# A change to a kernel

A Trainium2 kernel in Tile. Each change is traced through the code before it is run; then its result is given, and at the end why.

## The inputs

From the reference program:

~~~python
D_MODEL = 2048
BATCH = 1
SEQ = 256
DEPTH = 1
D_FF = 5632
FFN_RES_SCALE = 0.5
FOURIER_WIDTH = D_MODEL // 2
FOURIER_GROUPS = 4
FOURIER_GROUP_DIM = FOURIER_WIDTH // FOURIER_GROUPS
LRU_WIDTH = D_MODEL // 2
LRU_HEADS = 8
LRU_HEAD_DIM = LRU_WIDTH // LRU_HEADS
LRU_C = 8.0
N_DIRECTIONS = 2
CONV_WIDTH = 4
CONV_PAD_LEFT = 2
CONV_PAD_RIGHT = CONV_WIDTH - 1 - CONV_PAD_LEFT
N_BRANCHES = 2
IN_WIDTH = FOURIER_WIDTH + 2 * LRU_WIDTH + N_BRANCHES * D_MODEL
RMS_EPS = 1e-6
kernel_name = 'hybrid_fnet_rglru_macaron_encoder'
_drawn_inputs = setup_inputs
def setup_inputs(seed: int = 0) -> dict:
    key = jax.random.key(seed)
    ks = jax.random.split(key, 24)
    L, D, F = DEPTH, D_MODEL, D_FF
    H, Hd = LRU_HEADS, LRU_HEAD_DIM
    def nrm(k, shape, fan_in):
        return jax.random.normal(k, shape, jnp.float32) * (fan_in ** -0.5)
    def gain(k, shape):
        return 1.0 + 0.01 * jax.random.normal(k, shape, jnp.float32)
    def bias(k, shape):
        return 0.01 * jax.random.normal(k, shape, jnp.float32)
    a_c = jax.random.uniform(ks[14], (L, N_DIRECTIONS, H, Hd), jnp.float32, 0.9, 0.999)
    s_lam = a_c ** (1.0 / LRU_C)
    lru_lambda = jnp.log(s_lam) - jnp.log1p(-s_lam)
    return {
        'x': jax.random.normal(ks[0], (BATCH, SEQ, D), jnp.float32),
        'ffn1_norm': gain(ks[1], (L, D)),
        'ffn1_w_gate': nrm(ks[2], (L, D, F), D),
        'ffn1_w_up': nrm(ks[3], (L, D, F), D),
        'ffn1_w_down': nrm(ks[4], (L, F, D), F),
        'mix_norm': gain(ks[5], (L, D)),
        'w_in': nrm(ks[6], (L, D, IN_WIDTH), D),
        'b_gates': bias(ks[7], (L, N_BRANCHES, D)),
        'conv_w': nrm(ks[8], (L, CONV_WIDTH, LRU_WIDTH), CONV_WIDTH),
        'conv_b': bias(ks[9], (L, LRU_WIDTH)),
        'lru_wa': nrm(ks[10], (L, N_DIRECTIONS, H, Hd, Hd), Hd),
        'lru_ba': bias(ks[11], (L, N_DIRECTIONS, H, Hd)),
        'lru_wx': nrm(ks[12], (L, N_DIRECTIONS, H, Hd, Hd), Hd),
        'lru_bx': bias(ks[13], (L, N_DIRECTIONS, H, Hd)),
        'lru_lambda': lru_lambda,
        'proj_a': nrm(ks[15], (L, FOURIER_WIDTH, D), FOURIER_WIDTH),
        'proj_b': nrm(ks[16], (L, LRU_WIDTH, D), LRU_WIDTH),
        'w_out': nrm(ks[17], (L, D, D), D),
        'ffn2_norm': gain(ks[18], (L, D)),
        'ffn2_w_gate': nrm(ks[19], (L, D, F), D),
        'ffn2_w_up': nrm(ks[20], (L, D, F), D),
        'ffn2_w_down': nrm(ks[21], (L, F, D), F),
        'final_norm': gain(ks[22], (D,)),
    }
def setup_inputs(seed=0):
    import zlib
    import numpy as np
    out = dict(_drawn_inputs(seed))
    spreads = {}
    factors = {'ffn1_norm': 8.0,
     'mix_norm': 23.437,
     'b_gates': 46.238,
     'lru_ba': 64.0,
     'lru_bx': 53.038,
     'ffn2_norm': 63.893,
     'final_norm': 32.016,
     'conv_b': 8.0}
    for name, (base, spread) in spreads.items():
        noise = np.random.default_rng([zlib.crc32(name.encode()), seed]).standard_normal(out[name].shape)
        drawn = base * np.exp(spread * noise) if base else spread * noise
        out[name] = __import__('jax').numpy.asarray(drawn.astype(out[name].dtype))
    for name, factor in factors.items():
        out[name] = (out[name] * factor).astype(out[name].dtype)
    return out
~~~

## The kernel

This version passes the check below.

~~~python
from contextlib import ExitStack
import concourse.bass as bass
import concourse.tile as tile
from concourse import mybir
from concourse._compat import with_exitstack
F32 = mybir.dt.float32
F32R = mybir.dt.float32r
AF = mybir.ActivationFunctionType
ALU = mybir.AluOpType
P = 128
T = 256
D = 2048
F = 5632
KD = D // P
KF = F // P
NH = 8
EPS = 1e-6
CH = 16
PC = 8
WARM = 10
X_AFTER = {1: 4, 2: 8, 4: 12}
HT = 130
NB = F // 512
SPLIT = [0] + [3, 4] * 5
GROUPS_DN = [(2, 4)] + [(1, KF)] * (KD // 2 - 2)
def pair_order(s):
    rest, seven = list(range(s, 8)), list(range(s))
    out = [rest.pop(0)]
    while rest or seven:
        if len(rest) > len(seven) + 1 or not seven:
            out.append(rest.pop(0))
        else:
            out.append(seven.pop(0))
            if rest:
                out.append(rest.pop(0))
    return out
C_G1, C_GM, C_G2, C_GF = 0, 16, 32, 48
C_BG = 64
C_CW = 96
C_CB = 128
C_BA = 136
C_BX = 152
C_LAM = 168
NPAR = 184
@with_exitstack
def encoder_kernel(ctx: ExitStack, tc, xT, par, tab, gu1, dn1, win, gates_w, proj, wout, gu2, dn2, eye, outT):
    nc = tc.nc
    ACT, DVE, PE, SP = nc.scalar, nc.vector, nc.tensor, nc.sync
    no_sync = mybir.DependencyInfo(mybir.DependencyClass.NoSync, mybir.DependencyReason.DATA)
    def traced():
        return nc.cur_bb.bb.instructions
    def keep_order(start):
        last = {}
        for i in traced()[start:]:
            if i.engine in last:
                tc.add_manual_dep(i, last[i.engine].name, no_sync, reason="the program's order")
            last[i.engine] = i
    const = ctx.enter_context(tc.tile_pool(name="const", bufs=1))
    wraw = ctx.enter_context(tc.tile_pool(name="wraw", bufs=3))
    unit = ctx.enter_context(tc.tile_pool(name="unit", bufs=35))
    wspl = ctx.enter_context(tc.tile_pool(name="wspl", bufs=8))
    work = ctx.enter_context(tc.tile_pool(name="work", bufs=2))
    psum = ctx.enter_context(tc.tile_pool(name="psum", bufs=4, space=bass.MemoryType.PSUM))
    dram = ctx.enter_context(tc.tile_pool(name="dram", bufs=1, space=bass.MemoryType.DRAM))
    pr = const.tile([P, NPAR], F32, name="pr")
    ones = const.tile([P, P], F32, name="ones")
    DVE.memset(ones, 1.0)
    sp8 = const.tile([P, 16], F32, name="sp8")
    nsp8 = const.tile([P, 16], F32, name="nsp8")
    ACT.copy(sp8, ones[:, 0:16])
    ident = const.tile([P, P], F32, name="ident")
    def unit_tile(dt, shape=(P, 2, 512), name="u"):
        return unit.tile(list(shape), dt, tag="u", name=name)
    class Residual:
        def __init__(self):
            self.new()
        def new(self):
            self.tiles = [unit_tile(F32, (P, 4, T), name="x") for _ in range(KD // 4)]
        def __getitem__(self, key):
            p, k, t = key
            if isinstance(k, int):
                return self.tiles[k // 4][p, k % 4, t]
            assert k.start // 4 == (k.stop - 1) // 4
            return self.tiles[k.start // 4][p, k.start % 4:k.start % 4 + k.stop - k.start, t]
        def put(self, to):
            for i, t in enumerate(self.tiles):
                SP.dma_start(to[:, 4 * i:4 * i + 4, :], t)
        def get(self, src):
            self.new()
            for i, t in enumerate(self.tiles):
                SP.dma_start(t, src[:, 4 * i:4 * i + 4, :])
    x = Residual()
    def new_ps():
        return psum.tile([P, 2, 512], F32, tag="ps", name="ps")
    def col(c):
        return pr[:, c:c + 1]
    warm = new_ps()
    for i in range(WARM):
        PE.matmul(warm[:, 0, 0:P], lhsT=ones, rhs=ones, start=True, stop=True)
    streams = [("gu1", gu1), ("dn1", dn1), ("win", win), ("gates", gates_w), ("proj", proj), ("wout", wout),
               ("gu2", gu2), ("dn2", dn2)]
    chunks, items, first_item = [], [], {}
    for nm, ap in streams:
        first_item[nm] = len(items)
        for c in range(ap.shape[0]):
            if nm in ("gu1", "gu2"):
                blk, n = divmod(c, 8)
                seven = pair_order(SPLIT[blk])[n] < SPLIT[blk]
                items.append((len(chunks), "seven" if seven else "eight" if SPLIT[blk] else "plain"))
            else:
                items += [(len(chunks), h) for h in range(CH // PC)]
            chunks.append(ap[c])
    raws, pieces = {}, {}
    st = {"load": 0, "prep": 0}
    def load_upto(c):
        while st["load"] <= min(c, len(chunks) - 1):
            r = wraw.tile([P, CH * P], F32, tag="raw", name="raw")
            if st["load"] == 0:
                SP.dma_start(pr[:, 0:C_BG], par[:, 0:C_BG])
                SP.dma_start(x[:, 0:2, :], xT[:, 0:2, :])
                SP.dma_start(r[:, 0:4 * P], chunks[0][:, 0:4 * P])
                SP.dma_start(x[:, 2:4, :], xT[:, 2:4, :])
                SP.dma_start(r[:, 4 * P:8 * P], chunks[0][:, 4 * P:8 * P])
                SP.dma_start(r[:, 8 * P:16 * P], chunks[0][:, 8 * P:16 * P])
            elif st["load"] <= 4:
                c = st["load"]
                half = CH * P // 2
                SP.dma_start(r[:, 0:half], chunks[c][:, 0:half])
                SP.dma_start(r[:, half:], chunks[c][:, half:])
                if c in X_AFTER:
                    k = X_AFTER[c]
                    SP.dma_start(x[:, k:k + 4, :], xT[:, k:k + 4, :])
                if c == 4:
                    SP.dma_start(pr[:, C_BG:], par[:, C_BG:])
            else:
                SP.dma_start(r, chunks[st["load"]])
            raws[st["load"]] = r
            st["load"] += 1
    def hi_lo(src, cuts=((0, 2),), pool=None):
        hi, lo = ((pool or wspl).tile([P, 2, 512], F32R, tag="u" if pool else "w", name=n) for n in ("whi", "wlo"))
        for a, b in cuts:
            ACT.copy(hi[:, a:b, :], src[:, a:b, :])
            DVE.tensor_tensor(lo[:, a:b, :], src[:, a:b, :], hi[:, a:b, :].bitcast(F32), ALU.subtract)
        return hi, lo
    def prep_eight(r, first, pool=None):
        out = {}
        for i, names in ((0, ("B12", "B11")), (2, ("B21", "B22"))):
            hi, lo = hi_lo(r[:, i:i + 2, :], ((0, 1), (1, 2)) if first and i == 0 else ((0, 2),), pool)
            for k, n in enumerate(names):
                out[n] = (hi[:, k, :], lo[:, k, :])
        return out
    def prep_seven(r, out):
        b13, b22, t24h, t13h = (unit_tile(F32R, name=n) for n in ("bh", "b22", "t24h", "t13h"))
        t13, t24 = unit_tile(F32, name="t13"), unit_tile(F32, name="t24")
        ACT.copy(b13, r[:, 1:3, :])
        ACT.copy(b22[:, 0, :], r[:, 3, :])
        DVE.tensor_tensor(t13, r[:, 0:4:3, :], r[:, 1::-1, :], ALU.subtract)
        DVE.tensor_tensor(t24[:, 0, :], r[:, 3, :], t13[:, 0, :], ALU.subtract)
        DVE.tensor_tensor(t24[:, 1, :], r[:, 2, :], t24[:, 0, :], ALU.subtract)
        out["B22"] = (b22[:, 0, :], b22[:, 1, :])
        def rest():
            ACT.copy(t24h, t24)
            ACT.copy(t13h, t13)
            DVE.tensor_tensor(b22[:, 1, :], r[:, 3, :], b22[:, 0, :].bitcast(F32), ALU.subtract)
            for names, src, hi in ((("B11", "B21"), r[:, 1:3, :], b13), (("T2", "T4"), t24, t24h), (("T1", "T3"), t13, t13h)):
                lo = unit_tile(F32R, name="lo")
                DVE.tensor_tensor(lo, src, hi.bitcast(F32), ALU.subtract)
                for k, n in enumerate(names):
                    out[n] = (hi[:, k, :], lo[:, k, :])
        return rest
    def prep_upto(q, between=None):
        while st["prep"] <= min(q, len(items) - 1):
            i = st["prep"]
            c, kind = items[i]
            load_upto(c + 2)
            r = raws[c].rearrange("p (s w) -> p s w", s=4)
            if kind == "seven":
                pieces[i] = {}
                rest = prep_seven(r, pieces[i])
                if between is not None:
                    between()
                rest()
            elif kind in ("eight", "plain"):
                pieces[i] = prep_eight(r, i == 0, unit if kind == "plain" and c % 2 else None)
            else:
                hi, lo = hi_lo(r[:, 2 * kind:2 * kind + 2, :])
                pieces[i] = tuple(z.rearrange("p a w -> p (a w)") for z in (hi, lo))
            st["prep"] += 1
            if st["prep"] == len(items) or items[st["prep"]][0] != c:
                del raws[c]
    LOOK = 2
    def run_stream(nm, ops, tile0=0, hooks={}):
        base = first_item[nm] + tile0 // PC
        for q0 in range(0, len(ops), PC):
            q = base + q0 // PC
            prep_upto(q + LOOK)
            hooks.get(q0 // PC, lambda: None)()
            hi, lo = pieces.pop(q)
            group = ops[q0:q0 + PC]
            for t, (o, mv, first, last, done, wide) in enumerate(group):
                w = hi[:, t * P:(t + 1) * P]
                if wide:
                    PE.matmul(o[:, 0:512], lhsT=w, rhs=mv(0, 512), start=first, stop=False)
                else:
                    PE.matmul(o[:, 0:256], lhsT=w, rhs=mv(0, 256), start=first, stop=False)
                    PE.matmul(o[:, 0:256], lhsT=w, rhs=mv(256, 512), start=False, stop=False)
            for t, (o, mv, first, last, done, wide) in enumerate(group):
                PE.matmul(o[:, 0:256], lhsT=lo[:, t * P:(t + 1) * P], rhs=mv(0, 256), start=False, stop=last)
            for op in group:
                if op[4] is not None:
                    op[4]()
    class Pair:
        def __init__(self):
            self.ps = None
        def side(self, i):
            def get():
                if self.ps is None:
                    self.ps = new_ps()
                return self.ps[:, i, :]
            return get
    class Lazy:
        def __init__(self, get):
            self.get, self.v = get, None
        def __getitem__(self, k):
            if self.v is None:
                self.v = self.get()
            return self.v[k]
    def pair_ops(jobs, cut=None, wide=True, each=False):
        n = len(jobs[0][0])
        cut = cut or n
        sides = []
        for m0, m1, done in jobs:
            pair = Pair()
            for i, movs in enumerate((m0, m1)):
                if each:
                    pair = Pair()
                    last = lambda done=done, pair=pair, i=i: done(pair.ps, i)
                else:
                    last = (lambda done=done, pair=pair: done(pair.ps)) if i else None
                sides.append((Lazy(pair.side(i)), movs, last))
        ops = []
        for k0 in range(0, n, cut):
            for o, movs, done in sides:
                for k in range(k0, k0 + cut):
                    ops.append((o, movs[k], k == 0, k == n - 1, done if k == n - 1 else None, wide))
        return ops
    def mov(tile_, i):
        return lambda a, b: tile_[:, i, a:b]
    def gather(ps, scale=None, name="t"):
        s = work.tile([P, 2, T], F32, tag="s", name="s")
        ACT.copy(s, ps[:, :, 256:512])
        t = work.tile([P, 2, T], F32, tag="t", name=name, bufs=3)
        DVE.tensor_tensor(t, ps[:, :, 0:256], s, ALU.add)
        return t
    def times_r(out, t, R):
        DVE.tensor_tensor(out, t, R.unsqueeze(1).to_broadcast([P, 2, T]), ALU.mult)
    def split_to(src, hi, lo):
        ACT.copy(hi, src)
        DVE.tensor_tensor(lo, src, hi.bitcast(F32), ALU.subtract)
    def gain_split(j, cg, mt):
        for i in range(2):
            k = 2 * j + i
            ACT.activation(mt[:, i, 0:256], x[:, k, :], AF.Copy, scale=col(cg + k))
            DVE.scalar_tensor_tensor(mt[:, i, 256:512], x[:, k, :], col(cg + k),
                                     mt[:, i, 0:256].bitcast(F32), ALU.mult, ALU.subtract)
    def sq_acc(j, acc):
        sq = acc if j == 0 else work.tile([P, 2, T], F32, tag="sq", name="sq")
        ACT.activation(sq, x[:, 2 * j:2 * j + 2, :], AF.Square)
        if j:
            DVE.tensor_tensor(acc, acc, sq, ALU.add)
    def rms_scale(acc):
        ps = new_ps()
        for i in range(2):
            PE.matmul(ps[:, 0, 0:256], lhsT=ones, rhs=acc[:, i, :], start=i == 0, stop=i == 1)
        ss = work.tile([P, 2, T], F32, tag="s", name="ss")
        ms, sd = ss[:, 0, :], ss[:, 1, :]
        DVE.tensor_scalar(ms, ps[:, 0, 0:256], 1.0 / D, EPS, ALU.mult, ALU.add)
        ACT.activation(sd, ms, AF.Sqrt)
        ye = work.tile([P, 2, T], F32, tag="t", name="ye", bufs=3)
        y, e = ye[:, 0, :], ye[:, 1, :]
        DVE.reciprocal(y, sd)
        DVE.tensor_tensor(e, ms, y, ALU.mult)
        DVE.tensor_tensor(e, e, y, ALU.mult)
        DVE.tensor_scalar(e, e, -0.5, 1.5, ALU.mult, ALU.add)
        R = work.tile([P, T], F32, tag="R", name="R")
        DVE.tensor_tensor(R, y, e, ALU.mult)
        return R
    def new_acc():
        return work.tile([P, 2, T], F32, tag="acc", name="acc")
    BANKS = ("P3", "P2", "P4", "X", "P1", "P6", "P5", "P7")
    EIGHT = [("P3", "A11", "B12"), ("P3", "A12", "B22"), ("P2", "A11", "B11"), ("P2", "A12", "B21"),
             ("P4", "A21", "B11"), ("P4", "A22", "B21"), ("X", "A21", "B12"), ("X", "A22", "B22")]
    SEVEN = [("P3", "S4", "B22"), ("P2", "A12", "B21"), ("P4", "A22", "T4"), ("P1", "A11", "B11"), ("P6", "S2", "T2"),
             ("P5", "S1", "T1"), ("P7", "S3", "T3")]
    def act_part(norm, p, name):
        i = int(name[1:])
        if name[0] == "S":
            t = norm.sm[p]
            return tuple(t[:, z, P * (i - 1):P * i] for z in range(2))
        row, k = i // 10 - 1, i % 10 - 1
        t = norm.m[p]
        return tuple(t[:, k, 256 * z + P * row:256 * z + P * (row + 1)] for z in range(2))
    def gate_up(nm, norm, hooks, gd, cols_at):
        base = first_item[nm]
        pb = [new_ps() for _ in range(4)]
        bank = {n: pb[i // 2][:, i % 2, :] for i, n in enumerate(BANKS)}
        late, ready, EARLY = [], [], 4
        def combine(b, n):
            g = late[0](n)
            if n == 4:
                late.pop(0)
                ready.append((b, g))
        def block(b):
            R = norm.cols
            a, d, g = (unit_tile(F32, name=n) for n in ("ga", "gd", "gb"))
            if SPLIT[b] == 0:
                def evict(n):
                    ACT.copy((a if n in ("P2", "P4") else d)[:, int(n in ("P4", "X")), :], bank[n])
                def rest(step):
                    if step < 2:
                        ACT.activation(a[:, step, :], a[:, step, :], AF.Silu, scale=norm.cols[:, step:step + 1])
                    if step > 2:
                        i = step - 3
                        DVE.scalar_tensor_tensor(g[:, i, :], d[:, i, :], norm.cols[:, i:i + 1], a[:, i, :], ALU.mult, ALU.mult)
                    return g
                return evict, rest
            c = unit_tile(F32, name="gc")
            xt = work.tile([P, 2 * T], F32, tag="s", name="xt")
            to = {"X": xt, "P3": d[:, 1, :], "P2": a[:, 0, :], "P1": g[:, 0, :], "P4": d[:, 0, :], "P6": a[:, 1, :],
                  "P5": c[:, 1, :], "P7": c[:, 0, :]}
            def evict(n):
                ACT.copy(to[n], bank[n])
            def add_to(o, t):
                nc.gpsimd.dma_start(o, t, accum_op=ALU.add)
            def both(t):
                return t.to_broadcast([P, 2, 512])
            def rest(step):
                if step == 0:
                    DVE.tensor_tensor(a, a, both(g[:, 0:1, :]), ALU.add)
                    DVE.tensor_tensor(xt, xt, c[:, 1, :], ALU.add)
                    DVE.tensor_tensor(c, c, both(a[:, 1:2, :]), ALU.add)
                elif step == 1:
                    add_to(d, c)
                    add_to(xt, c[:, 0, :])
                elif step == 2:
                    ACT.activation(a[:, 0, :], a[:, 0, :], AF.Silu, scale=R[:, 0:1])
                elif step == 3:
                    ACT.activation(d[:, 0, :], d[:, 0, :], AF.Silu, scale=R[:, 1:2])
                    DVE.scalar_tensor_tensor(g[:, 0, :], d[:, 1, :], R[:, 0:1], a[:, 0, :], ALU.mult, ALU.mult)
                else:
                    DVE.scalar_tensor_tensor(g[:, 1, :], xt, R[:, 1:2], d[:, 0, :], ALU.mult, ALU.mult)
                return g
            return evict, rest
        def turn(b, g):
            o = pb[3]
            for j in range(4):
                for h in range(2):
                    PE.transpose(o[:, j // 2, 256 * (j % 2) + P * h:256 * (j % 2) + P * (h + 1)],
                                        g[:, h, P * j:P * (j + 1)], ident)
            gt = unit_tile(F32, name="gt")
            ACT.copy(gt, o)
            ACT.dma_start(gd[b], gt)
        for b in range(NB):
            s = SPLIT[b]
            order = pair_order(s)
            todo = []
            for n, p in enumerate(order):
                prods = SEVEN if p < s else EIGHT
                if b == 0 and n == 0:
                    prods = sorted(prods, key=lambda z: z[1] in ("A12", "A22"))
                todo.append([(o, p, x, y) for o, x, y in prods])
            flat = [z[0] for w in todo for z in w]
            left = {o: flat.count(o) for o in set(flat)}
            begun, gone, out = set(), set(), []
            for n, w in enumerate(todo):
                q = base + 8 * b + n
                prep_upto(q + 1)
                hooks.get(8 * b + n, lambda: None)()
                if 8 * b + n == cols_at:
                    norm.columns(pb[2])
                parts = pieces.pop(q)
                for i, (o, p, x, y) in enumerate(w):
                    if b > 1 and n == 1 and i == 3:
                        turn(*ready.pop(0))
                    (xh, xl), (yh, yl) = act_part(norm, p, x), parts[y]
                    left[o] -= 1
                    for k, (lhs, rhs) in enumerate(((xh, yh), (xh, yl), (xl, yh))):
                        PE.matmul(bank[o], lhsT=lhs, rhs=rhs, start=o not in begun, stop=left[o] == 0 and k == 2)
                        begun.add(o)
                full = [o for i in range(0, 8, 2) for o in BANKS[i:i + 2] if o in left and left[o] == 0 and o not in gone
                        and all(left.get(z, 0) == 0 for z in BANKS[i:i + 2])]
                gone.update(full)
                if full and not out:
                    out.extend(block(b))
                    late.append(out[1])
                def empty(k):
                    for o in full[:k]:
                        out[0](o)
                    del full[:k]
                prep_upto(q + LOOK, lambda: empty(EARLY))
                empty(8)
                if b and n < 5:
                    combine(b - 1, n)
        return lambda n: combine(NB - 1, n), lambda: turn(*ready.pop(0))
    def ffn(gu_nm, dn_nm, norm, after, cols_at, hooks={}, last=None, dn_hooks={}):
        start = len(traced())
        gd = [dram.tile([P, 2, 512], F32, name=f"{dn_nm}_{b}") for b in range(NB)]
        G, raw_g = [], []
        def load_g(b):
            if b < NB:
                t = unit_tile(F32, name="gf")
                SP.dma_start(t, gd[b])
                raw_g.append(t)
        def split_g(b):
            if b < NB:
                for i in range(2):
                    G.append(unit_tile(F32R, name="G"))
                    split_to(raw_g[b][:, i, :].rearrange("p (a t) -> p a t", a=2), G[-1][:, :, 0:256], G[-1][:, :, 256:512])
        hooks = dict(hooks) | {8 * NB - 4: lambda: load_g(0), 8 * NB - 3: lambda: load_g(1), 8 * NB - 1: lambda: split_g(0)}
        combine, turn = gate_up(gu_nm, norm, hooks, gd, cols_at)
        def ahead(t):
            def run():
                if t < 5:
                    combine(t)
                if t in (1, 5):
                    turn()
                load_g(t + 2)
                split_g(t + 1)
            return run
        dn_hooks = dict(dn_hooks) | {2 * t: ahead(t) for t in range(NB)}
        movs = [(lambda a, b, k=k: G[k // 2][:, k % 2, a:b]) for k in range(KF)]
        jobs = []
        for j in range(KD // 2):
            def done(ps, j=j):
                residual(ps, j, 0.5)
                after(j)
            jobs.append((movs, movs, done))
        def last_done(ps, i):
            k = KD - 2 + i
            DVE.scalar_tensor_tensor(x[:, k, :], ps[:, i, 0:256], 0.5, x[:, k, :], ALU.mult, ALU.add)
            last(i)
        ops, j = [], 0
        for n, cut in GROUPS_DN:
            if last and j == KD // 2 - 1:
                ops += pair_ops([(movs, movs, last_done)], wide=False, each=True)
            else:
                ops += pair_ops(jobs[j:j + n], cut)
            j += n
        run_stream(dn_nm, ops, 0, dn_hooks)
        keep_order(start)
    def residual(ps, j, scale):
        xs = x[:, 2 * j:2 * j + 2, :]
        s = work.tile([P, 2, T], F32, tag="s", name="s")
        ACT.activation(s, ps[:, :, 256:512], AF.Copy, scale=scale)
        DVE.tensor_tensor(s, s, xs, ALU.add)
        DVE.scalar_tensor_tensor(xs, ps[:, :, 0:256], scale, s, ALU.mult, ALU.add)
    def root_columns(tot, y):
        ms, e = (work.tile([P, 2], F32, tag=n, name=n, bufs=1) for n in ("sm1", "sm3"))
        DVE.tensor_scalar(ms, tot[:, 0:2, 0], 1.0 / D, EPS, ALU.mult, ALU.add)
        ACT.activation(y, ms, AF.Sqrt)
        DVE.reciprocal(y, y)
        DVE.tensor_tensor(e, y, y, ALU.mult)
        DVE.scalar_tensor_tensor(e, e, -0.5, ms, ALU.mult, ALU.mult)
        DVE.scalar_tensor_tensor(y, e, 1.5, y, ALU.add, ALU.mult)
    class Norm:
        def __init__(self, cg):
            self.cg, self.m, self.R, self.acc, self.sm, self.cols = cg, [], None, None, {}, None
        def moving(self, j):
            mt = unit_tile(F32R, name="m")
            gain_split(j, self.cg, mt)
            self.m.append(mt)
        def square(self, j):
            if j == 0:
                self.acc = new_acc()
            sq_acc(j, self.acc)
        def sums(self, p):
            xg = work.tile([P, 2, T], F32, tag="t", name="xg", bufs=3)
            for i in range(2):
                ACT.activation(xg[:, i, :], x[:, 2 * p + i, :], AF.Copy, scale=col(self.cg + 2 * p + i))
            sf = work.tile([P, 4, P], F32, tag="s", name="sf")
            a11, a21, a12, a22 = (xg[:, k, P * h:P * (h + 1)] for k in range(2) for h in range(2))
            DVE.tensor_tensor(sf[:, 0, :], a21, a22, ALU.add)
            DVE.tensor_tensor(sf[:, 2, :], a11, a21, ALU.subtract)
            DVE.tensor_tensor(sf[:, 1, :], sf[:, 0, :], a11, ALU.subtract)
            DVE.tensor_tensor(sf[:, 3, :], a12, sf[:, 1, :], ALU.subtract)
            t = unit_tile(F32R, name="sm")
            split_to(sf.rearrange("p a t -> p (a t)"), t[:, 0, :], t[:, 1, :])
            self.sm[p] = t
        def columns(self, tot):
            for h in range(2):
                for i in range(2):
                    PE.matmul(tot[:, h, 0:1], lhsT=self.acc[:, i, h * P:(h + 1) * P], rhs=ones[:, 0:1],
                                     start=i == 0, stop=i == 1)
            self.cols = const.tile([P, 2], F32, name=f"cols{self.cg}")
            root_columns(tot, self.cols)
        def tile_ready(self, j):
            self.moving(j)
            self.square(j)
        def scale(self):
            if self.R is None:
                self.R = rms_scale(self.acc)
            return self.R
    def tables():
        tbc, tbt = unit_tile(F32, name="tbc"), unit_tile(F32, name="tbt")
        ACT.dma_start(tbc[:, :, 0:256], tab[:, :, 0:256])
        ACT.dma_start(tbt[:, :, 0:2 * HT], tab[:, :, 256:256 + 2 * HT])
        tch, tcos, tsin = (unit_tile(F32R, name=n) for n in ("tch", "tcos", "tsin"))
        split_to(tbc[:, :, 0:256], tch[:, :, 0:256], tch[:, :, 256:512])
        split_to(tbt[:, :, 0:HT], tcos[:, :, 0:HT], tcos[:, :, HT:2 * HT])
        split_to(tbt[:, :, HT:2 * HT], tsin[:, :, 0:HT], tsin[:, :, HT:2 * HT])
        return tch, tcos, tsin
    def decay():
        lam = pr[:, C_LAM:C_LAM + 16]
        ab = work.tile([P, 16], F32, tag="sm1", name="ab", bufs=1)
        ACT.activation(ab, lam, AF.Abs)
        ex = work.tile([P, 16], F32, tag="sm2", name="ex", bufs=1)
        ACT.activation(ex, ab, AF.Exp, scale=-1.0)
        dn = work.tile([P, 16], F32, tag="sm3", name="dn", bufs=1)
        DVE.tensor_scalar(dn, ex, 2.0, None, ALU.add)
        DVE.reciprocal(dn, dn)
        z = work.tile([P, 16], F32, tag="sm4", name="z", bufs=1)
        DVE.tensor_tensor(z, ex, dn, ALU.mult)
        z2 = work.tile([P, 16], F32, tag="sm5", name="z2", bufs=1)
        DVE.tensor_tensor(z2, z, z, ALU.mult)
        acc = work.tile([P, 16], F32, tag="sm6", name="pacc", bufs=1)
        DVE.memset(acc, 2.0 / 19)
        for n in range(17, 0, -2):
            DVE.tensor_tensor(acc, acc, z2, ALU.mult)
            DVE.tensor_scalar(acc, acc, 2.0 / n, None, ALU.add)
        DVE.tensor_tensor(acc, acc, z, ALU.mult)
        mx = work.tile([P, 16], F32, tag="sm7", name="mx", bufs=1)
        DVE.tensor_scalar(mx, lam, -1.0, 0.0, ALU.mult, ALU.max)
        DVE.tensor_tensor(mx, mx, acc, ALU.add)
        DVE.tensor_scalar(sp8, mx, 8.0, None, ALU.mult)
        DVE.tensor_scalar(nsp8, mx, -8.0, None, ALU.mult)
    def mix(nm, after):
        m, R_get = nm.m, nm.scale
        movs = [mov(m[k // 2], k % 2) for k in range(KD)]
        zhl, v, vhl, gl, gates, yhl = [], [], [], [], [], []
        def win_pairs(n, done):
            ops = []
            for j in range(n):
                ops += pair_ops([(movs, movs, lambda ps, j=j: done(j, ps))], KD // 2)
            return ops
        def rec_done(j, ps):
            R = R_get()
            t = gather(ps)
            zp = work.tile([P, 2, 260], F32, tag="zp", name="zp", bufs=1)
            DVE.memset(zp[:, :, 0:2], 0.0)
            DVE.memset(zp[:, :, 258:260], 0.0)
            times_r(zp[:, :, 2:258], t, R)
            if j % 2 == 0:
                v.append(unit_tile(F32, (P, 4, T), name="v"))
            vt = v[j // 2]
            vh = unit_tile(F32R, name="vh")
            for i in range(2):
                h = 2 * j + i
                o = vt[:, 2 * (j % 2) + i, :]
                w = [col(C_CW + 4 * h + k) for k in range(4)]
                ACT.activation(o, zp[:, i, 0:256], AF.Identity, scale=w[0], bias=col(C_CB + h))
                for k in range(1, 4):
                    DVE.scalar_tensor_tensor(o, zp[:, i, k:k + 256], w[k], o, ALU.mult, ALU.add)
            vs = vt[:, 2 * (j % 2):2 * (j % 2) + 2, :]
            split_to(vs, vh[:, :, 0:256], vh[:, :, 256:512])
            vhl.append(vh)
        def four_done(j, ps):
            t = gather(ps)
            times_r(t, t, R_get())
            zt = unit_tile(F32R, name="zt")
            split_to(t, zt[:, :, 0:256], zt[:, :, 256:512])
            zhl.append(zt)
        def gelu_done(j, ps):
            t = gather(ps)
            times_r(t, t, R_get())
            if j % 2 == 0:
                gl.append(unit_tile(F32, (P, 4, T), name="gl"))
            ACT.activation(gl[j // 2][:, 2 * (j % 2):2 * (j % 2) + 2, :], t, AF.Gelu_apprx_tanh)
        def gate_done(d, ps):
            t = gather(ps)
            times_r(t, t, R_get())
            if d % 2 == 0:
                gates.append(unit_tile(F32, (P, 4, T), name="gt"))
            for b in range(2):
                ACT.activation(gates[d // 2][:, 2 * (d % 2) + b, :], t[:, b, :], AF.Sigmoid, bias=col(C_BG + 16 * b + d))
        ahl = []
        def dft_channels(g):
            zt = zhl[g]
            ps = new_ps()
            for b in range(2):
                n = 0
                for k in range(2):
                    for z, t in ((0, 0), (0, 1), (1, 0)):
                        PE.matmul(ps[:, b, 0:256], lhsT=zt[:, k, 256 * z + b * P:256 * z + (b + 1) * P],
                                         rhs=tch[:, k, 256 * t:256 * (t + 1)], start=n == 0, stop=n == 5)
                        n += 1
            ab = unit_tile(F32R, name="ab")
            split_to(ps[:, :, 0:256], ab[:, :, 0:256], ab[:, :, 256:512])
            ahl.append((ab, ps))
        def dft_tokens(g):
            ab, ps = ahl[g]
            po = new_ps()
            for i, tabl in ((0, tcos), (1, tsin)):
                for k in range(2):
                    PE.matmul(po[:, i, 0:2 * HT], lhsT=ab[:, k, i * P:(i + 1) * P], rhs=tabl[:, k, 0:2 * HT],
                                     start=k == 0, stop=False)
                    PE.matmul(po[:, i, 0:HT], lhsT=ab[:, k, 256 + i * P:256 + (i + 1) * P], rhs=tabl[:, k, 0:HT],
                                     start=False, stop=k == 1)
            p128 = ps[0:1, 0, 256:256 + HT]
            n = 0
            for k in range(2):
                for z, t in ((0, 0), (0, 1), (1, 0)):
                    c0 = 256 * z + P
                    PE.matmul(p128, lhsT=ab[:, k, c0:c0 + 1], rhs=tcos[:, k, t * HT:(t + 1) * HT],
                                     start=n == 0, stop=n == 5)
                    n += 1
            s = work.tile([P, 2, T], F32, tag="s", name="s")
            pq = work.tile([P, 2, T], F32, tag="t", name="pq", bufs=3)
            y = work.tile([P, 2, T], F32, tag="t", name="y", bufs=3)
            ACT.copy(s[:, :, 0:HT], po[:, :, HT:2 * HT])
            DVE.tensor_tensor(pq[:, :, 0:HT], po[:, :, 0:HT], s[:, :, 0:HT], ALU.add)
            DVE.memset(pq[0:1, 1, 0:HT], 0.0)
            DVE.tensor_tensor(y[:, 0, 0:129], pq[:, 0, 0:129], pq[:, 1, 0:129], ALU.subtract)
            DVE.tensor_tensor(y[:, 1, 0:129], pq[:, 0, 0:129], pq[:, 1, 0:129], ALU.add)
            ACT.copy(y[0:1, 1, 0:129], p128[:, 0:129])
            ACT.copy(y[:, :, 129:256], y[:, ::-1, 127:0:-1])
            ACT.copy(y[0:1, :, 129:256], y[0:1, :, 127:0:-1])
            yt = unit_tile(F32R, name="ya")
            split_to(y, yt[:, :, 0:256], yt[:, :, 256:512])
            yhl.append(yt)
        def gelu_dft_done(j, ps):
            gelu_done(j, ps)
            if j < 3:
                dft_channels(j + 1)
            dft_tokens(j)
        ri, us, yb = {}, {}, []
        def lru_gate_done(h, which, ps):
            if (which, h // 2) not in ri:
                ri[which, h // 2] = unit_tile(F32, (P, 2, 2, T), name="ri")
            o = ri[which, h // 2]
            for d in range(2):
                ACT.activation(o[:, h % 2, d, :], ps[:, d, 0:256], AF.Sigmoid, bias=col((C_BA, C_BX)[which] + 2 * h + d))
        def lru_tanh(h):
            if h % 2 == 0:
                us[h // 2] = unit_tile(F32, (P, 2, 2, T), name="uu")
            for d in range(2):
                ACT.activation(us[h // 2][:, h % 2, d, :], ri[0, h // 2][:, h % 2, d, :], AF.Tanh,
                               scale=sp8[:, 2 * h + d:2 * h + d + 1])
        def lru_exp(h):
            for d in range(2):
                r = ri[0, h // 2][:, h % 2, d, :]
                ACT.activation(r, r, AF.Exp, scale=nsp8[:, 2 * h + d:2 * h + d + 1])
        def lru_root(p):
            a, u, ig = (z.rearrange("p a b t -> p (a b t)") for z in (ri[0, p], us[p], ri[1, p]))
            q = unit_tile(F32, (P, 4 * T), name="q")
            DVE.tensor_tensor(q, a, a, ALU.mult)
            DVE.scalar_tensor_tensor(u, q, 1.0, u, ALU.add, ALU.mult)
            ACT.activation(u, u, AF.Sqrt)
            DVE.tensor_tensor(u, u, ig, ALU.mult)
        def lru_scan(h):
            a, u = ri[0, h // 2][:, h % 2, :, :], us[h // 2][:, h % 2, :, :]
            vv = v[h // 4][:, h % 4, :]
            DVE.tensor_tensor(u, u, vv.unsqueeze(1).to_broadcast([P, 2, T]), ALU.mult)
            DVE.tensor_tensor_scan(u[:, 0, :], a[:, 0, :], u[:, 0, :], 0.0, ALU.mult, ALU.add)
            DVE.tensor_tensor_scan(u[:, 1, ::-1], a[:, 1, ::-1], u[:, 1, ::-1], 0.0, ALU.mult, ALU.add)
        def lru_out(p):
            u = us[p]
            y = work.tile([P, 2, T], F32, tag="t", name="yr", bufs=3)
            DVE.tensor_tensor(y, u[:, :, 0, :], u[:, :, 1, :], ALU.add)
            DVE.tensor_tensor(y, y, gl[p // 2][:, 2 * (p % 2):2 * (p % 2) + 2, :], ALU.mult)
            yt = unit_tile(F32R, name="yb")
            split_to(y, yt[:, :, 0:256], yt[:, :, 256:512])
            yb.append(yt)
        lru_hooks = {}
        for c in range(2):
            q = 144 * (c + 1) // PC + 1
            for n, f in enumerate([(lru_tanh, h) for h in range(4 * c, 4 * c + 4)] +
                                  [(lru_exp, h) for h in range(4 * c, 4 * c + 4)] +
                                  [(lru_root, p) for p in range(2 * c, 2 * c + 2)] +
                                  [(g, z) for p in range(2 * c, 2 * c + 2)
                                   for g, z in ((lru_scan, 2 * p), (lru_scan, 2 * p + 1), (lru_out, p))]):
                lru_hooks[q + n] = lambda f=f: f[0](f[1])
        run_stream("win", win_pairs(4, four_done), 0)
        tch, tcos, tsin = tables()
        run_stream("win", win_pairs(4, rec_done), 128)
        dft_channels(0)
        run_stream("win", win_pairs(4, gelu_dft_done), 256)
        ops = []
        for d in range(KD):
            ops += pair_ops([(movs, movs, lambda ps, d=d: gate_done(d, ps))], KD // 2)
            if d < NH:
                mv = [mov(vhl[d // 2], d % 2)]
                for which in range(2):
                    ops += pair_ops([(mv, mv, lambda ps, h=d, which=which: lru_gate_done(h, which, ps))], wide=False)
        run_stream("gates", ops, 0, lru_hooks)
        mg = []
        ops = []
        for d in range(KD):
            def done(ps, d=d):
                t = gather(ps)
                DVE.tensor_tensor(t, t, gates[d // 2][:, 2 * (d % 2):2 * (d % 2) + 2, :], ALU.mult)
                g = work.tile([P, T], F32, tag="g", name="mgd")
                DVE.tensor_tensor(g, t[:, 0, :], t[:, 1, :], ALU.add)
                if d % 2 == 0:
                    mg.append(unit_tile(F32R, name="mg"))
                split_to(g, mg[d // 2][:, d % 2, 0:256], mg[d // 2][:, d % 2, 256:512])
            ops += pair_ops([([mov(yhl[k // 2], k % 2) for k in range(8)], [mov(yb[k // 2], k % 2) for k in range(8)], done)])
        run_stream("proj", ops)
        ops = []
        for j in range(KD // 2):
            def done(ps, j=j):
                residual(ps, j, 1.0)
                after(j)
            mvs = [mov(mg[k // 2], k % 2) for k in range(KD)]
            ops += pair_ops([(mvs, mvs, done)], KD // 2)
        run_stream("wout", ops)
    n1 = Norm(C_G1)
    load_upto(2)
    for j in range(2):
        n1.moving(j)
        prep_upto(j)
    def each(f, js):
        return lambda: [f(j) for j in js]
    hooks = {0: each(n1.moving, [2, 3]), 1: each(n1.moving, [4, 5]), 2: each(n1.moving, [6]), 3: each(n1.moving, [7]),
             4: each(n1.square, range(3)), 5: each(n1.square, range(3, 6)), 6: each(n1.square, range(6, 8)),
             7: lambda: ACT.dma_start(ident, eye), 8: each(n1.sums, [3])}
    hooks |= {k: (lambda k=k, h=h: (h(), n1.sums(k - 3))) for k, h in list(hooks.items()) if 3 <= k <= 5}
    nm = Norm(C_GM)
    ffn("gu1", "dn1", n1, nm.tile_ready, 8, hooks, dn_hooks={14: lambda: x.get(xT), 30: decay})
    n2 = Norm(C_G2)
    mix(nm, n2.tile_ready)
    acc = new_acc()
    sums = []
    def gain(k):
        ACT.activation(x[:, k, :], x[:, k, :], AF.Copy, scale=col(C_GF + k))
    def final_pair(j):
        if j == KD // 2 - 1:
            return
        sq_acc(j, acc)
        if j == 0:
            ACT.activation(nsp8[:, 0:1], acc[:, 0, 0:1], AF.Sqrt)
        gain(2 * j)
        gain(2 * j + 1)
    def add_sums(t, start, stop):
        for h in range(2):
            PE.matmul(sums[0][:, h, 0:1], lhsT=t[:, h * P:(h + 1) * P], rhs=ones[:, 0:1], start=start, stop=stop)
    def final_last(i):
        k = KD - 2 + i
        sq = work.tile([P, 2, T], F32, tag="sq", name="sq")
        if i == 0:
            sums.append(new_ps())
            ACT.activation(sq[:, 0, :], x[:, k, :], AF.Square)
            DVE.tensor_tensor(acc[:, 0, :], acc[:, 0, :], sq[:, 0, :], ALU.add)
        else:
            DVE.tensor_tensor(sq[:, 0, :], x[:, k, :], x[:, k, :], ALU.mult)
            add_sums(sq[:, 0, :], False, True)
        gain(k)
    def sums_so_far():
        add_sums(acc[:, 0, :], True, False)
        add_sums(acc[:, 1, :], False, False)
    xd = dram.tile([P, KD, T], F32, name="xd")
    ffn("gu2", "dn2", n2, final_pair, 2, {2 + p: (lambda p=p: n2.sums(p)) for p in range(4)} | {6: lambda: x.put(xd)},
        last=final_last, dn_hooks={14: lambda: x.get(xd), 86: sums_so_far})
    tot = sums[0]
    y = work.tile([P, 2], F32, tag="sm2", name="sm2", bufs=1)
    root_columns(tot, y)
    Rp = new_ps()[:, 0, 0:256]
    dg = work.tile([P, T], F32, tag="R", name="dg")
    for h in range(2):
        DVE.tensor_scalar(dg[:, h * P:(h + 1) * P], ident, y[:, h:h + 1], None, ALU.mult)
        PE.matmul(Rp[:, h * P:(h + 1) * P], lhsT=ones, rhs=dg[:, h * P:(h + 1) * P], start=True, stop=True)
    for j in range(KD // 2):
        xs = x[:, 2 * j:2 * j + 2, :]
        DVE.tensor_tensor(xs, xs, Rp.unsqueeze(1).to_broadcast([P, 2, T]), ALU.mult)
        SP.dma_start(outT[:, 2 * j:2 * j + 2, :], xs)
def kernel(**inputs):
    import numpy as np
    import concourse.bacc as bacc
    from concourse.bass_utils import run_bass_kernel_spmd
    a = {k: np.asarray(v) for k, v in inputs.items()}
    def tiles(w):
        k, n = w.shape
        return w.reshape(k // P, P, n // P, P).transpose(2, 0, 1, 3)
    def chunked(t):
        t = t.reshape(-1, P, P)
        return np.ascontiguousarray(t.reshape(-1, CH, P, P).transpose(0, 2, 1, 3).reshape(-1, P, CH * P))
    def per_part(v):
        return v.reshape(-1, P).T
    def pairs(t):
        t = t.reshape(-1, 2, 2, KD // 2, P, P)
        return t.transpose(0, 2, 1, 3, 4, 5).reshape(-1, P, P)
    def gate_up(n):
        g, u = (a[f"{n}_w_{z}"][0].reshape(8, 2, P, NB, 512) for z in ("gate", "up"))
        out = np.empty((NB, 8, P, 4, 512), np.float32)
        for b in range(NB):
            for i, p in enumerate(pair_order(SPLIT[b])):
                for k, (z, h) in enumerate(((u, 0), (g, 0), (g, 1), (u, 1))):
                    out[b, i, :, k] = z[p, h, :, b]
        return out.reshape(NB * 8, P, CH * P)
    def down(n):
        t = tiles(a[f"{n}_w_down"][0])
        out, d = [], 0
        for c, cut in GROUPS_DN:
            g = t[2 * d:2 * (d + c)].reshape(2 * c, KF // cut, cut, P, P)
            out.append(g.transpose(1, 0, 2, 3, 4).reshape(-1, P, P))
            d += c
        return chunked(np.concatenate(out))
    w = a["w_in"][0]
    order = np.concatenate([256 * g + np.concatenate([np.arange(P + 1), np.arange(255, P, -1)]) for g in range(4)])
    four, rec, gelu, gts = (tiles(z) for z in (w[:, :1024][:, order], w[:, 1024:2048], w[:, 2048:3072], w[:, 3072:]))
    win = chunked(np.concatenate([pairs(four), pairs(rec), pairs(gelu)], axis=0))
    gts = pairs(np.stack([gts[:16], gts[16:]], axis=1)).reshape(16, 32, P, P)
    wa = a["lru_wa"][0].transpose(1, 0, 2, 3)
    wx = a["lru_wx"][0].transpose(1, 0, 2, 3)
    lru = np.concatenate([wa, wx], axis=1)
    gates = chunked(np.concatenate([np.concatenate([gts[:NH], lru], axis=1).reshape(-1, P, P),
                                    gts[NH:].reshape(-1, P, P)], axis=0))
    proj = chunked(np.stack([tiles(a["proj_a"][0][order]), tiles(a["proj_b"][0])], axis=1))
    cw = a["conv_w"][0].reshape(4, NH, P).transpose(2, 1, 0).reshape(P, 32)
    def heads(v):
        return v[0].reshape(2, NH, P).transpose(2, 1, 0).reshape(P, 16)
    par = np.concatenate([
        per_part(a["ffn1_norm"][0]), per_part(a["mix_norm"][0]), per_part(a["ffn2_norm"][0]), per_part(a["final_norm"]),
        per_part(a["b_gates"][0]), cw, per_part(a["conv_b"][0]),
        heads(a["lru_ba"]), heads(a["lru_bx"]), heads(a["lru_lambda"]),
    ], axis=1)
    cs = np.arange(256)
    kept = cs[:P + 1]
    rows = np.concatenate([cs[:P], cs[P:P + 1], cs[:P:-1]])
    def angle(i, j):
        return 2.0 * np.pi * ((i[:, None] * j[None, :]) % 256) / 256.0
    tab = np.concatenate([np.cos(angle(rows, kept)), np.sin(angle(rows, kept[1:P])),
                          np.cos(angle(cs, cs[:HT])), np.sin(angle(cs, cs[:HT]))], axis=1) / 16.0
    tab = tab.astype(np.float32).reshape(2, P, 256 + 2 * HT).transpose(1, 0, 2)
    xT = a["x"][0].T.reshape(KD, P, T).transpose(1, 0, 2)
    arrays = {
        "xT": xT, "par": par, "tab": tab,
        "gu1": gate_up("ffn1"), "dn1": down("ffn1"),
        "win": win, "gates_w": gates, "proj": proj, "wout": chunked(pairs(tiles(a["w_out"][0]))),
        "gu2": gate_up("ffn2"), "dn2": down("ffn2"),
    }
    arrays["eye"] = np.eye(P, dtype=np.float32)
    arrays = {k: np.ascontiguousarray(v) for k, v in arrays.items()}
    nc = bacc.Bacc("TRN2", target_bir_lowering=False, num_devices=1, dynamic_dma_scratch_size=1024)
    args = [nc.dram_tensor(k, v.shape, mybir.dt.from_np(v.dtype), kind="ExternalInput").ap() for k, v in arrays.items()]
    out = nc.dram_tensor("outT", (P, KD, T), F32, kind="ExternalOutput").ap()
    with tile.TileContext(nc) as tc:
        encoder_kernel(tc, *args, out)
    r = run_bass_kernel_spmd(nc, [arrays], core_ids=[0])
    got = r.results[0]["outT"]
    return np.ascontiguousarray(got.transpose(2, 1, 0).reshape(1, T, D))
~~~

## The check

Each version is built for the chip and then run in the instruction-level simulator with its race detector on. The run must end, and the outputs must be finite and agree with the reference within bounds. A version can fail by a data race, a semaphore race, a deadlock, NaN or inf, wrong values, a read of memory that it has not written, or a refusal by the build. The simulator fills memory that was never written with NaN and refuses most reads of bytes that still belong to an earlier tile. Tile gives a tile its slot at its first write; tiles of one tag take their slots in the order in which the code first writes them, while other ready work may be reordered; a deadlock over slots is found when the kernel is built.

## Change 1, to the kernel above

~~~diff
--- before.py
+++ after.py
@@ -22,7 +22,7 @@
 HT = 130
 NB = F // 512
 SPLIT = [0] + [3, 4] * 5
-GROUPS_DN = [(2, 4)] + [(1, KF)] * (KD // 2 - 2)
+GROUPS_DN = [(3, 4)] + [(1, KF)] * (KD // 2 - 3)
 def pair_order(s):
     rest, seven = list(range(s, 8)), list(range(s))
     out = [rest.pop(0)]
@@ -189,11 +189,14 @@
             if st["prep"] == len(items) or items[st["prep"]][0] != c:
                 del raws[c]
     LOOK = 2
-    def run_stream(nm, ops, tile0=0, hooks={}):
+    def run_stream(nm, ops, tile0=0, hooks={}, later=False):
         base = first_item[nm] + tile0 // PC
+        waiting = []
         for q0 in range(0, len(ops), PC):
             q = base + q0 // PC
             prep_upto(q + LOOK)
+            if waiting and q0 // PC % 2:
+                waiting.pop(0)()
             hooks.get(q0 // PC, lambda: None)()
             hi, lo = pieces.pop(q)
             group = ops[q0:q0 + PC]
@@ -207,7 +210,9 @@
             for t, (o, mv, first, last, done, wide) in enumerate(group):
                 PE.matmul(o[:, 0:256], lhsT=lo[:, t * P:(t + 1) * P], rhs=mv(0, 256), start=False, stop=last)
             for op in group:
-                if op[4] is not None:
+                if op[4] is not None and later and q0 + PC < len(ops):
+                    waiting.append(op[4])
+                elif op[4] is not None:
                     op[4]()
     class Pair:
         def __init__(self):
@@ -402,8 +407,8 @@
                 if b and n < 5:
                     combine(b - 1, n)
         return lambda n: combine(NB - 1, n), lambda: turn(*ready.pop(0))
-    def ffn(gu_nm, dn_nm, norm, after, cols_at, hooks={}, last=None, dn_hooks={}):
-        start = len(traced())
+    def ffn(gu_nm, dn_nm, norm, after, cols_at, hooks={}, last=None, dn_hooks={}, start=None):
+        start = len(traced()) if start is None else start
         gd = [dram.tile([P, 2, 512], F32, name=f"{dn_nm}_{b}") for b in range(NB)]
         G, raw_g = [], []
         def load_g(b):
@@ -427,7 +432,7 @@
                 load_g(t + 2)
                 split_g(t + 1)
             return run
-        dn_hooks = dict(dn_hooks) | {2 * t: ahead(t) for t in range(NB)}
+        dn_hooks = dict(dn_hooks) | {3 * t: ahead(t) for t in range(NB)}
         movs = [(lambda a, b, k=k: G[k // 2][:, k % 2, a:b]) for k in range(KF)]
         jobs = []
         for j in range(KD // 2):
@@ -446,7 +451,7 @@
             else:
                 ops += pair_ops(jobs[j:j + n], cut)
             j += n
-        run_stream(dn_nm, ops, 0, dn_hooks)
+        run_stream(dn_nm, ops, 0, dn_hooks, True)
         keep_order(start)
     def residual(ps, j, scale):
         xs = x[:, 2 * j:2 * j + 2, :]
@@ -713,6 +718,7 @@
             mvs = [mov(mg[k // 2], k % 2) for k in range(KD)]
             ops += pair_ops([(mvs, mvs, done)], KD // 2)
         run_stream("wout", ops)
+    start = len(traced())
     n1 = Norm(C_G1)
     load_upto(2)
     for j in range(2):
@@ -725,7 +731,7 @@
              7: lambda: ACT.dma_start(ident, eye), 8: each(n1.sums, [3])}
     hooks |= {k: (lambda k=k, h=h: (h(), n1.sums(k - 3))) for k, h in list(hooks.items()) if 3 <= k <= 5}
     nm = Norm(C_GM)
-    ffn("gu1", "dn1", n1, nm.tile_ready, 8, hooks, dn_hooks={14: lambda: x.get(xT), 30: decay})
+    ffn("gu1", "dn1", n1, nm.tile_ready, 8, hooks, dn_hooks={14: lambda: x.get(xT), 46: decay}, start=start)
     n2 = Norm(C_G2)
     mix(nm, n2.tile_ready)
     acc = new_acc()
~~~

### Trace

1. The diff in order:
- `GROUPS_DN`: three output pairs open together with cut 4, then five single pairs. Touches PSUM tag "ps" and the host packing.
- `run_stream`: `later` queues done callbacks and pops one at odd groups.
- `ffn`: `start` parameter.
- `ahead` hooks move from 2t to 3t.
- the down stream is called with `later=True`.
- `start = len(traced())` is taken before n1.
- `decay` moves from key 30 to 46.

2. Counts of `GROUPS_DN`. 3 + 5 = 8 pairs = KD // 2. The host's `down` walks the same list: for (3, 4) it reshapes `t[0:6]` to (6, 11, 4) and moves the cut index outermost, the order in which `pair_ops` emits. The first group has 6·44 = 264 ops, exactly 33 groups of 8. Each later pair has 88 ops = 11 groups: pair 3 in 33..43, pair 4 in 44..54, pair 5 in 55..65, pair 6 in 66..76, pair 7 in 77..87. Total 704 tiles = 44 chunks. Weights and ops agree.

3. Does each G exist before its read? One cut is 6·4 = 24 ops = 3 groups, so cut t occupies groups 3t..3t+2 and reads k = 4t..4t+3, thus `G[2t]`, `G[2t+1]`. These come from `split_g(t)`, run by `ahead(t-1)` at 3(t-1). For t=0 it runs in gate_up's hook 8·NB−1. Middle trip t=5: split at group 12, read at 15. Last t=10: split at 27, read at 30..32. For the raw reload, `load_g(9)` at group 21 follows the turn at group 3; `load_g(10)` at 24 follows the turn at 15. All closed.

4. Hook keys collide? `dict(dn_hooks) | {3 * t: ...}` lets the right side win. New keys are 0,3,...,30. Key 30 would have lost `decay`, which now sits at 46; 86 is free as well. Key 14 was previously 2·7, so `ahead(7)` replaced `x.get(...)` and it never ran. Now 14 is no multiple of 3, so both `x.get` calls run for the first time. This is the change that the diff does not spell out.

5. Is `x.get(xT)` right in ffn1? x has not been modified: `moving`, `square` and `sums` only read it, and all n1 hooks lie in gate_up at keys up to 8. The reload gives the same bytes. The first update is `residual` in pair 0's callback, popped at group 31, after 14. `x.new()` replaces the list, and every later `x[...]` resolves the new tiles at call time. Shapes: `t` is [P,4,T], the source slice is 4 of KD.

6. Is `x.get(xd)` right in ffn2? `6: lambda: x.put(xd)` traces four DMAs from x to xd after wout, whose stream uses `later=False`, so every `residual(ps, j, 1.0)` precedes it. They cover k 0..15, the whole of xd. The get at dn group 14 reads the same slices. The Trainium skill says two DMAs on one engine are not ordered without a semaphore; xd is a pool tile, so the framework's tracked read-after-write dependency supplies that wait, as it does for `gd`. The first update of x in ffn2 is again at group 31. No update falls between put and get.

7. Unit slots with the new x tiles (35). Old x has its last accessor before dn, so its four slots go free there. At group 14 the trace holds 12 G tiles, one gf, the final block's g and little else; four more fit. Peak in dn1: at most 22 G + 4 x + 8 m = 34, as in the passing code, where x also held four slots. After group 27 no gf remains undivided. SP order: the x loads come after earlier loads whose slots are released by already traced work, so nothing behind them on SP is needed. No deadlock over unit slots.

8. PSUM. Four slots, each two banks. The three pairs first write at groups 0, 1 and 2, taking the slots of `pb[0..2]`, whose evictions were traced by `empty(8)` at the end of gate_up. `pb[3]` remains needed for `turn` at 3 and 15. Does pair 3 need a fourth before that? It starts at group 33, after the turn's `ACT.copy(gt, o)`. The slot is free then. Pairs 1 and 2 may still be undrained at 33; live tiles are pairs 1, 2, 3 plus one just drained: within four.

9. Callbacks. Pair 0 ends in group 30 and pops at 31; pair 1 ends 31, pops 33; pair 2 ends 32, pops 35. Pair 3 ends 43, pops 45; pair 4 ends 54, pops 55; pair 5 ends 65, pops 67; pair 6 ends 76, pops 77. Order is preserved, so `nm.m.append` stays in k order. Pair 4 writes a new slot at 44, long after pairs 0..2 drained; pair 5 starts at 55 and the pop at 55 precedes its matmuls.

10. Is anything left in `waiting` at the end? The final op is in group 87, where `q0 + PC < len(ops)` is false, so it runs at once. In ffn2 the last pair has `each=True`: side 0's last op is index 43, group 77+5 = 82, queued, popped at 83. `sums_so_far` at 86 needs `sums[0]`, appended in that callback: 83 < 86. The acc addition by pair 6 is at 77. Then `final_last(1)` adds with stop after 87. Live PSUM: side 0, side 1, sums. Starts and stops in sums fall in two different banks, one group each. Closed.

11. `keep_order` from the earlier start. It adds same-engine program-order edges over the preamble. Raw ring of three: loads 0..2, then load 3 comes after item 0's prep in the trace. `n1.moving(0)` and `(1)` read x k 0..3, loaded at chunk 0. Program order is itself feasible there, so the edges make no cycle.

12. `decay` at 46: `pr[:, C_BG:]` was loaded at chunk 4; its writes to `sp8`, `nsp8` precede mix. The sm1 and sm3 slots from n1's `root_columns` are dead by then.

13. Forecast: no fault found. The riskiest new access is the xd reload, now alive at group 14; the put at key 6 covering all 16 blocks, with no x update until group 31, closes it. A pass is expected.

Verdict before the run: it passes the check (chance of passing: 90 in 100).

### Result

The version passed the check. It also gave the right result on a Trainium2 chip.

## Why change 1 passed

A near version read memory that it had not written, or went out of bounds:

~~~text
RuntimeError: Attempt to read data for sbuf tensor nsp8_79 (id: 9) accessed memory that's uninitialized
~~~

From that version to this one:

~~~diff
--- before.py
+++ after.py
@@ -732,5 +732,5 @@
     hooks |= {k: (lambda k=k, h=h: (h(), n1.sums(k - 3))) for k, h in list(hooks.items()) if 3 <= k <= 5}
     nm = Norm(C_GM)
-    ffn("gu1", "dn1", n1, nm.tile_ready, 8, hooks, dn_hooks={14: lambda: x.get(xT), 30: decay}, start=start)
+    ffn("gu1", "dn1", n1, nm.tile_ready, 8, hooks, dn_hooks={14: lambda: x.get(xT), 46: decay}, start=start)
     n2 = Norm(C_G2)
     mix(nm, n2.tile_ready)
~~~

The easiest place to break is the hook table of the down stream. `dict(dn_hooks) | {3 * t: ahead(t) for t in range(NB)}` gives the right-hand entry every shared key. With NB = 11 those keys are 0, 3, …, 30. The rule that decides is Python's dict union, so it comes from the code.

`46: decay` keeps the line right: 46 is not among those keys and lies inside the 88 groups, so `decay` runs before `mix`. The near version had `30: decay`, which `ahead(10)` replaced. `decay` holds the only writes to all of `nsp8` before `mix`. The message names `nsp8`; the reader is likely `lru_exp`, with `scale=nsp8[...]`. `lru_tanh` reads `sp8` earlier, but `ACT.copy(sp8, ones[:, 0:16])` had filled that, so it raised nothing. Under the old `2 * t` the keys stopped at 20 and 30 was free.

The other tight place is PSUM: three open pairs plus `pb[3]` fill four slots. Pair 3 first writes at group 33, after the last `turn` at group 15, and the popped callbacks drain the earlier pairs. The version passed in the simulator and on the chip.

The trace in hindsight. The forecast was right. Step 4 decided it: it found that key 30 would have lost `decay` and that key 14 had been overridden by `ahead(7)`, so both `x.get` calls run only now. The near version's message confirms the first half.

Recounted: 33 + 5·11 = 88 groups; 12 G tiles at group 14; callbacks popped at 31, 33, 35, 45, 55, 67, 77.

Two steps closed on an assertion more than a count: step 7 ("little else" in the unit slots) and step 11 ("Program order is itself feasible"). The build and run settle both for this version, as well as the reload through `xd`.

To carry over. When a change renumbers the keys of one of two merged hook tables, list both key sets and see which entries are now replaced and which, replaced before, now run; then check that each buffer written only by a replaced hook still has a writer before its first read.
